# A change to a kernel

A Trainium2 kernel in Tile. Each change is traced through the code before it is run; then its result is given, and at the end why.

## The inputs

From the reference program:

~~~python
D_MODEL = 1024
BATCH = 1
SEQ = 512
DEPTH = 1
DEC_BATCH = 8
DEC_SEQ = 8
PAST_LEN = 4096
PAGE_SIZE = 128
N_META = 16
CHUNK = 64
CONV_W = 4
RMS_EPS = 1e-6
GDN_HEADS = 4
GDN_DK = 128
GDN_DV = 128
GDN_WIDTH = GDN_HEADS * GDN_DV
GDN_CONV_DIM = GDN_HEADS * (2 * GDN_DK + GDN_DV)
MLSTM_HEADS = 4
MLSTM_DK = 128
MLSTM_DV = 128
MLSTM_WIDTH = MLSTM_HEADS * MLSTM_DV
MLSTM_CONV_DIM = 2 * MLSTM_HEADS * MLSTM_DK
IN_SPLITS = (GDN_HEADS * GDN_DK, GDN_HEADS * GDN_DK, GDN_HEADS * GDN_DV, GDN_HEADS, GDN_HEADS, GDN_HEADS * GDN_DV,
             MLSTM_HEADS * MLSTM_DK, MLSTM_HEADS * MLSTM_DK, MLSTM_HEADS * MLSTM_DV, MLSTM_HEADS, MLSTM_HEADS, MLSTM_HEADS * MLSTM_DV,
             D_MODEL, D_MODEL)
N_IN = 2 * (GDN_HEADS * (2 * GDN_DK + 2 * GDN_DV + 2)) + 2 * D_MODEL
PEER_HEADS = 8
N_KEYS = 128
N_EXPERTS = N_KEYS * N_KEYS
PEER_TOPK = 16
PEER_DQ = 256
KEY_HALF = PEER_DQ // 2
PEER_BLOCK = 128
kernel_name = 'hybrid_gdn_mlstm_peer_step'
~~~

The reference program's inputs, by name, type and shape:

~~~text
x_prompt: float32 [1, 512, 1024]
x_sample: float32 [8, 8, 1024]
state_gdn_S: float32 [1, 8, 4, 128, 128]
state_gdn_conv: float32 [1, 8, 3, 1536]
state_mlstm_C: float32 [1, 8, 4, 128, 128]
state_mlstm_n: float32 [1, 8, 4, 128]
state_mlstm_m: float32 [1, 8, 4]
state_mlstm_conv: float32 [1, 8, 3, 1024]
meta_tokens: float32 [16, 1024]
norm_mix: float32 [1, 1024]
w_in: float32 [1, 1024, 6160]
conv_gdn: float32 [1, 4, 1536]
gdn_a_log: float32 [1, 4]
gdn_dt_bias: float32 [1, 4]
gdn_out_norm: float32 [1, 128]
conv_mlstm: float32 [1, 4, 1024]
mlstm_i_bias: float32 [1, 4]
mlstm_f_bias: float32 [1, 4]
mlstm_out_norm: float32 [1, 4, 128]
w_branch: float32 [1, 1024, 1024]
w_out: float32 [1, 1024, 1024]
norm_ffn: float32 [1, 1024]
peer_w_query: float32 [1, 1024, 2048]
peer_sub_keys: float32 [1, 8, 2, 128, 128]
peer_u: float32 [1, 16384, 1024]
peer_v: float32 [1, 16384, 1024]
norm_final: float32 [1024]
~~~

## The kernel

This version passes the check below. Parts that the changes do not touch are left out, as marked.

~~~python
# ... lines 1 to 3 stand in the diff
import concourse.tile as tile
from concourse import mybir
F32 = mybir.dt.float32
F32R = mybir.dt.float32r
BF = mybir.dt.bfloat16
F16 = mybir.dt.float16
I32 = mybir.dt.int32
U32 = mybir.dt.uint32
U8 = mybir.dt.uint8
AF = mybir.ActivationFunctionType
ALU = mybir.AluOpType
AX = mybir.AxisListType
PSUM = bass.MemoryType.PSUM
DRAM = bass.MemoryType.DRAM
P = 128
D = 1024
KC = D // P
NMETA = 16
LP = 528
NB, LS = 8, 8
T = LP + NB * LS
HT = T // 2
# ... lines 26 to 33 left out
NT = T - NMETA
PH = 8
NK = 128
TOPK = 16
SEG = [(256, NT - 256), (0, 256)]
NG = 128
ND = NT - NG
SEGD = [(0, ND)]
TBLK = [(t, min(P, ND - t)) for t in range(0, ND, P)]
GSC = 2.0 ** 15
TB = 16
TG = 8
NCAND = 8 * TOPK + 8
# ... lines 47 to 57 stand in the diff
    f = {}
    f["ident"] = np.eye(P)
    f["ones"] = np.ones((P, P))
    f["iota"] = np.broadcast_to(np.arange(P)[None, :], (P, P))
    f["maskp"] = np.where(s <= c, 0.0, NEG)
# ... lines 63 to 66 left out
    f["blks"] = ((s // LS == c // LS) & (s < 64) & (c < 64)) * 1.0
# ... lines 68 to 90 left out
PAR = {}
# ... lines 92 to 98 left out
class Net:
    def __init__(self, tc, I, O, dbg=None):
        self.tc, self.nc, self.I, self.O, self.dbg = tc, tc.nc, I, O, dbg or {}
        self.Sg = self.Cm = None
    def pool(self, name, bufs=1, **kw):
        return self.tc.tile_pool(name=name, bufs=bufs, **kw)
    def split(self, hi, lo, src, eng=None):
        self.last_hi = self.nc.scalar.activation(hi, src, AF.Copy)
        self.last_lo = (eng or self.nc.vector).tensor_sub(lo, src, hi.bitcast(F32))
    def mm3(self, out, wh, wl, xh, xl, start, stop):
        mm = self.nc.tensor.matmul
        mm(out, wh, xh, start=start, stop=False)
        mm(out, wh, xl, start=False, stop=False)
        self.last_mm = mm(out, wl, xh, start=False, stop=stop)
    def weights(self, src, n=KC, lo=None, pool=None):
        nc = self.nc
        raw = self.wraw.tile([P, n, P], F32, name="wr", tag="wr")
        self.last_raw = nc.sync.dma_start(raw, src)
        hi = self.whl.tile([P, n, P], F32R, name="wh", tag="wh")
        wl = self.whl.tile([P, n, P], F32R, name="wl", tag="wl")
        self.split(hi, wl, raw, lo)
        return hi, wl
    def rsqrt(self, v, work, tags=("rsq", "rst"), behind=None, **kw):
        nc = self.nc
        r = work.tile(list(v.shape), F32, name="rsq", tag=tags[0], **kw)
        t = work.tile(list(v.shape), F32, name="rst", tag=tags[1], **kw)
        root = nc.scalar.activation(r, v, AF.Sqrt)
        if behind is not None:
            self.after(root, behind)
        nc.vector.reciprocal(r, r)
        nc.vector.tensor_mul(t, r, r)
        nc.vector.tensor_mul(t, t, v)
        nc.vector.tensor_scalar(t, t, -0.5, 1.5, op0=ALU.mult, op1=ALU.add)
        nc.vector.tensor_mul(v, r, t)
    def rms_row(self, src, n, ps, pss, work):
        nc = self.nc
        row = ps.tile([1, 512], F32, name="rmsrow", tag="rmsbc")
# ... lines 136 to 140 left out
    def rms_add(self, row, src, k, work, bufs=2):
        nc = self.nc
        if k == 0:
            self.sqs = q = work.tile(list(src.shape), F32, name="rmssum", tag="rmssum", bufs=1)
        else:
            q = work.tile(list(src.shape), F32, name="rmssq", tag="rmssq", bufs=bufs)
        nc.scalar.activation(q, src, AF.Square)
        n = KC - 3
        if 0 < k <= n:
            nc.gpsimd.tensor_add(self.sqs, self.sqs, q)
        if k >= n:
            self.last_mm = nc.tensor.matmul(row, self.c("ones")[:, :1], q if k > n else self.sqs, start=k == n, stop=k == KC - 1)
    def rms_end(self, row, n, col, t, work):
# ... lines 154 to 156 left out
        rw = work.tile([1, n], F32, name="rmsrw", tag="rmsrw")
# ... lines 158 to 164 left out
        if nf < nb:
            nc.vector.memset(r, 1.0)
            w = n - nf * P
            nc.vector.tensor_scalar(r[:w, nf:], col[:w, nf:], 1.0 / D, EPS, op0=ALU.mult, op1=ALU.add)
        nc.vector.tensor_scalar(r[:, :nf], col[:, :nf], 1.0 / D, EPS, op0=ALU.mult, op1=ALU.add)
        self.rsqrt(r, work)
        for b in range(nb):
            w = min(P, n - b * P)
            nc.tensor.matmul(t[:, b * P:b * P + w], r[:w, b:b + 1].to_broadcast([w, P]), self.c("ident")[:w, :w],
                             start=True, stop=True)
        return t[:, :n]
    def c(self, name):
        o, w = CCOL[name]
        return self.cst0[:, o:o + w] if o < C0 else self.cst[:, o - C0:o - C0 + w]
# ... lines 179 to 181 left out
    def build(self):
        tc, nc, I, O = self.tc, self.nc, self.I, self.O
        self.right = ExitStack()
        with self.pool("const") as cp, self.pool("wraw", 3) as self.wraw, self.pool("whl", 2) as self.whl, \
                self.pool("spill", space=DRAM) as self.dp:
            self.cst0 = cp.tile([P, C0], F32, name="cst0")
# ... lines 188 to 200 stand in the diff
                self.gg = yp.tile([P, PH * TOPK], F32, name="gg")
                self.ga = yp.tile([P, PH * TOPK], F32, name="ga")
                with self.pool("x2") as xp:
# ... lines 204 to 213 stand in the diff
        self.xnl = [self.xp.tile([P, T], F32R, name=f"xnl{k}") for k in range(KC)]
        self.rb = self.xp.tile([P, T], F32, name="rb")
        with self.pool("nin", 1) as wp, self.pool("ninw", 3) as w2:
            one = wp.tile([P, 1], F32, name="one")
            nc.vector.memset(one, 1.0)
            nc.scalar.activation(one, one, AF.Copy)
            x = [wp.tile([P, T], F32, name=f"x{k}") for k in range(KC)]
            nc.scalar.dma_start(self.par0, I["par"][:, :PAR0])
            w0 = self.weights(I["w_in"][0])
            for k in range(KC):
                nc.sync.dma_start(x[k], I["xT"][:, k, :])
            for k in range(KC):
                g = self.p("norm_mix")[:, k:k + 1]
                nc.scalar.activation(self.xnh[k], x[k], AF.Copy, scale=g)
                nc.vector.scalar_tensor_tensor(self.xnl[k], x[k], g, self.xnh[k].bitcast(F32), op0=ALU.mult, op1=ALU.subtract)
            acc = [self.in_chunk(0, w0)]
            nc.sync.dma_start(self.cst0, I["cst"][:, :C0])
            nb = (T + P - 1) // P
            v = wp.tile([P, nb], F32, name="ss")
            nc.vector.memset(v, 1.0)
            for b in range(nb):
                n = min(P, T - b * P)
                t = w2.tile([P, D], F32, name="xt", tag="xt")
# ... lines 237 to 249 left out
                    nc.tensor.matmul(t[:, o:o + n], v[:n, b:b + 1].to_broadcast([n, P]), self.c("ident")[:n, :n], start=True, stop=True)
# ... lines 251 to 258 left out
    def in_chunk(self, i, w=None, o=0):
        wh, wl = w or self.weights(self.I["w_in"][i])
        ps = [self.pacc.tile([P, 512], F32, name=f"acc{j}", tag="acc") for j in range(2)]
        n = (T - o) // 2
        for k in range(KC):
            for j in range(2):
                sl = slice(o + j * n, o + (j + 1) * n)
                self.mm3(ps[j][:, :n], wh[:, k, :], wl[:, k, :], self.xnh[k][:, sl], self.xnl[k][:, sl], k == 0, k == KC - 1)
        return ps
    def conv_chunk(self, i, g, h, sq=None, ps=None):
        nc = self.nc
        ps = ps or self.in_chunk(i)
# ... lines 271 to 302 left out
    def load(self, g, bi, name, bufs=2):
# ... lines 304 to 309 left out
        cp, ps = self.colp, self.pmx
        w = cp.tile([P, KC, 16], F32, name="wsc")
        nc.sync.dma_start(w, self.I["w_sc"])
        wh = cp.tile([P, KC, 16], F32R, name="wsch")
        wl = cp.tile([P, KC, 16], F32R, name="wscl")
        self.split(wh, wl, w)
        row = cp.tile([16, T], F32, name="scrow", tag="rows", bufs=2)
# ... lines 317 to 322 left out
        pst = ps.tile([P, NBL, 16], F32, name="psc", tag="mx")
        for bi, (s0, n) in enumerate(BLK):
            nc.tensor.transpose(pst[:n, bi, :], row[:, s0:s0 + n], self.c("ident")[:16, :16])
# ... lines 326 to 328 left out
        for lo, hi, n in ((0, 1, 16), (1, 5, 128), (5, 6, 64)):
# ... lines 330 to 338 left out
        nc.scalar.activation(e, e, AF.Exp, scale=-1.0)
# ... lines 340 to 366 left out
        for lo, hi, n, tri, tot in ((0, 1, 16, "trip", "ones"), (1, 5, P, "trip", "ones"), (5, 6, 64, "tris", "blks")):
# ... lines 368 to 388 left out
        for dst, src in ((lf, gl[:, :, 4:8]), (li, logi)):
# ... lines 390 to 394 left out
                    nc.tensor.transpose(pr[:, o:o + n], src[:n, bi, :], self.c("ident")[:n, :n])
# ... lines 396 to 408 left out
            nc.tensor.transpose(pm[:, bi, :], m[:, s0:s0 + P], self.c("ident")[:H, :H])
# ... lines 410 to 412 left out
        for lo, hi, sel in ((0, 1, "selm"), (1, 5, "selp"), (5, 6, "sels")):
# ... lines 414 to 439 left out
        nc.scalar.activation(self.emx, mc, AF.Exp, scale=-1.0)
        rh = cp.tile([P, 3, H, NB], F32, name="rh")
        last = self.c("last64x8")[:64, None, :].to_broadcast([64, H, NB])
# ... lines 443 to 452 left out
        row = cp.tile([16, T], F32, name="catrow", tag="rows", bufs=2)
# ... lines 454 to 457 left out
                nc.tensor.transpose(pr[:, o:o + n], cat[:n, b0, :], self.c("ident")[:n, :n])
# ... lines 459 to 471 left out
            self.nc.tensor.transpose(t[:n, h, :], x4[:, h, sl], self.c("ident"))
        return t
    def ck(self, name, shape, bufs=2, dt=F32):
# ... lines 475 to 490 left out
        pt = self.pmx.tile([P, H, P], F32, name="pfin", tag="mx")
        for h in range(H):
            nc.tensor.transpose(pt[:, h, :n], on[:n, h, :], self.c("ident")[:n, :n])
# ... lines 494 to 498 left out
        mm = nc.tensor.matmul
        s0, n = BLK[bi]
        sl = slice(0, n)
        samp = bi == NBL - 1
        first = bi == 0
# ... lines 504 to 521 left out
        X = self.ck("X", [P, H, P])
        idb = self.c("ident")[:n, None, :n].to_broadcast([n, H, n])
# ... lines 524 to 531 left out
            pz = self.pmx.tile([P, H, P], F32, name="pz", tag="mx")
# ... lines 533 to 540 left out
            py = self.pmx.tile([P, H, P], F32, name="py", tag="mx")
# ... lines 542 to 549 left out
        pt = self.tok(k4, sl, n)
# ... lines 551 to 555 left out
        pt = self.tok(v4, sl, n)
# ... lines 557 to 559 left out
            pw = self.pmx.tile([P, H, P], F32, name="pw", tag="mx")
# ... lines 561 to 620 left out
        on = self.ck("on", [P, H, P])
# ... lines 622 to 644 left out
        mm = nc.tensor.matmul
        s0, n = BLK[bi]
        sl = slice(0, n)
        samp = bi == NBL - 1
        first = bi == 0
# ... lines 650 to 660 left out
        pt = self.tok(k4, sl, n)
        kw = self.ck("ke", [P, H, P])
        nc.vector.tensor_tensor(kw[:n], pt[:n], self.colb(self.wk_[:, bi, :], n), op=ALU.mult)
        pt = self.tok(v4, sl, n)
# ... lines 665 to 717 left out
        on = self.ck("on", [P, H, P])
# ... lines 719 to 726 left out
        ps = self.in_chunk(i, o=o)
# ... lines 728 to 736 left out
    def mixers(self):
        tc, nc, I, O = self.tc, self.nc, self.I, self.O
        with self.pool("col") as self.colp, self.pool("wk") as self.wk, \
                self.pool("pacc", 4, space=PSUM) as self.pacc, self.pool("pmx", 4, space=PSUM) as self.pmx, ExitStack() as ck:
            acc = self.first_chunks()
# ... lines 742 to 776 left out
    def branches(self):
# ... lines 778 to 780 left out
        for c in range(KC):
            t = op.tile([P, NT], F32, name="oraw", tag="ld", bufs=3)
            nc.sync.dma_start(t, self.spo[c // H][:, c % H, NMETA:])
            oh.append(op.tile([P, NT], F32R, name=f"oh{c}"))
            ol.append(op.tile([P, NT], F32R, name=f"ol{c}"))
            self.split(oh[c], ol[c], t)
    def merge(self):
        tc, nc, I = self.tc, self.nc, self.I
        oh, ol = self.o
        with self.pool("mg") as mp, self.pool("mw", 2) as wp, \
                self.pool("mps", 4, space=PSUM) as ps, self.pool("mps2", 1, space=PSUM) as ps2, self.pool("mps3", 1, space=PSUM) as ps3:
            mh = [mp.tile([P, NT], F32R, name=f"mh{c}") for c in range(KC)]
            ml = [mp.tile([P, NT], F32R, name=f"ml{c}") for c in range(KC)]
            for d in range(KC):
                wh, wl = self.weights(I["w_br"][d])
                sg = []
                for g in range(2):
                    t = wp.tile([P, NT], F32, name=f"sg{g}", tag=f"sg{g}")
                    nc.sync.dma_start(t, self.spl[8 + 2 * g + d // H][:, d % H, NMETA:])
                    sg.append(t)
                for o, w in SEG:
                    pa = [ps.tile([P, 512], F32, name="pbr", tag="ps") for _ in range(2)]
                    for g in range(2):
                        for k in range(H):
                            self.mm3(pa[g][:, :w], wh[:, H * g + k, :], wl[:, H * g + k, :], oh[H * g + k][:, o:o + w],
                                     ol[H * g + k][:, o:o + w], k == 0, k == H - 1)
                    for g in range(2):
                        v = sg[g][:, o:o + w]
                        nc.vector.tensor_tensor(v, v, pa[g][:, :w], op=ALU.mult)
# ... lines 810 to 815 stand in the diff
                    nc.sync.dma_start(x[:, :w], I["xT"][:, e, NMETA + o:NMETA + o + w])
                    po = ps.tile([P, 512], F32, name="po", tag="ps")
                    wh, wl = self.weights(I["w_out"][e])
                    for k in range(KC):
# ... lines 820 to 825 stand in the diff
        for k in range(KC):
            t = wp.tile([P, w], F32, name="xnt", tag="xnt")
            nc.vector.scalar_tensor_tensor(t, self.y[k][:, o:o + w], self.p(gain)[:, k:k + 1], rs, op0=ALU.mult, op1=ALU.mult)
            sink(k, t)
    def ffn_sink(self, o, w, ps):
        nc = self.nc
        hold = {}
        def sink(k, t):
            self.split(self.x2h[k][:, o:o + w], self.x2l[k][:, o:o + w], t)
            if o + w == NT:
                for x, (dst, v) in enumerate(((self.xt, t[:, w - NG:]), (self.yt, self.y[k][:, ND:]))):
                    if k % 4 == 0:
                        hold[x] = ps.tile([P, 4, P], F32, name=f"xtp{x}", tag=f"xtp{x}")
                    nc.tensor.transpose(hold[x][:, k % 4, :], v, self.c("ident"))
                    if k % 4 == 3:
                        nc.scalar.activation(dst[:, (k - 3) * P:(k + 1) * P], hold[x].rearrange("p a b -> p (a b)"), AF.Copy)
        return sink
    def top16(self, src, n, sv, si, work):
        nc = self.nc
        nc.vector.max(sv[:n, 0:8], src)
        nc.vector.max_index(si[:n, 0:8], sv[:n, 0:8], src)
        t = work.tile([P, src.shape[-1]], F32, name="mr", tag=f"mr{src.shape[-1]}")
# ... lines 848 to 881 stand in the diff
                    for x, (b, t0, n) in enumerate(here):
                        nc.scalar.activation(sc[:n, x, :], pc[:n, x, :], AF.Copy)
                        self.top16(sc[:n, x, :], n, sv[:, b, c // 2, c % 2, :], si[:, b, c // 2, c % 2, :], wp)
                prev = None
                for c in range(2 * PH):
                    wh, wl = self.weights(I["w_q"][c], lo=nc.gpsimd)
                    q = wp.tile([P, 320], F32, name="qT", tag="qT")
                    pq = self.pz.tile([P, 512], F32, name="pq", tag="acc")
                    for k in range(KC):
                        self.mm3(pq[:, :w], wh[:, k, :], wl[:, k, :], self.x2h[k][:, o:o + w], self.x2l[k][:, o:o + w],
                                 k == 0, k == KC - 1)
                    nc.scalar.activation(q[:, :w], pq[:, :w], AF.Copy)
# ... lines 894 to 946 stand in the diff
        nc.vector.tensor_scalar(au[:n], ti[:n], 4, None, op0=ALU.logical_shift_right)
        nc.vector.tensor_scalar(bu[:n], ti[:n], 15, None, op0=ALU.bitwise_and)
        a, r, t = small("ra"), small("rb"), small("rt")
        nc.vector.tensor_copy(a[:n], au[:n])
        nc.vector.tensor_copy(r[:n], bu[:n])
# ... lines 952 to 965 stand in the diff
                nc.vector.tensor_add(e[:n, :, :w, :], e[:n, :, :w, :], e[:n, :, w:2 * w, :])
# ... lines 967 to 1027 stand in the diff
        self.gstep += 1
        run, r = divmod(s, GL)
        nrun = PH * TOPK // GL
# ... lines 1031 to 1136 stand in the diff
            for k in range(KC):
# ... lines 1138 to 1147 stand in the diff
    A = {}
    h = np.concatenate([f("meta_tokens"), f("x_prompt")[0], f("x_sample").reshape(NB * LS, D)], axis=0)
    A["x"] = h
    A["xT"] = h.T.reshape(KC, P, T).transpose(1, 0, 2)
# ... lines 1152 to 1155 left out
    qa, ka, va, a, b, za, qb, kb, vb, ib, fb, ob, ga, gb = (w[:, offs[i]:offs[i + 1]] for i in range(14))
    A["w_in"] = chunks(np.concatenate([qa, ka, va, qb, kb, vb, za, ob, ga, gb], axis=1))
    A["w_sc"] = np.concatenate([a, b, ib, fb], axis=1).reshape(KC, P, 16).transpose(1, 0, 2)
# ... lines 1159 to 1161 left out
    A["keys"] = f("peer_sub_keys")[0].transpose(3, 0, 1, 2).reshape(P, 2 * PH, NK)
    A["ur"] = f("peer_u")[0]
    A["u"] = f("peer_u")[0].reshape(NK, NK, KC, P).transpose(1, 3, 2, 0)
    A["v"] = f("peer_v")[0].reshape(NK, NK, KC, P).transpose(1, 0, 2, 3)
    par = np.zeros((P, NPAR), np.float32)
    def put(n, v):
        o, wd = PAR[n]
# ... lines 1169 to 1207 left out
def kernel(**inputs):
# ... lines 1209 to 1212 left out
    I = {k: nc.dram_tensor("in_" + k, v.shape, mybir.dt.from_np(v.dtype), kind="ExternalInput").ap() for k, v in arrays.items()}
    O = {k: nc.dram_tensor("out_" + k, v, F32, kind="ExternalOutput").ap() for k, v in OUTS.items()}
# ... lines 1215 to 1218 left out
~~~

## The check

Each version is built for the chip and then run in the instruction-level simulator with its race detector on. The run must end, and the outputs must be finite and agree with the reference within bounds. A version can fail by a data race, a semaphore race, a deadlock, NaN or inf, wrong values, a read of memory that it has not written, or a refusal by the build. The simulator fills memory that was never written with NaN and refuses most reads of bytes that still belong to an earlier tile. Tile gives a tile its slot at its first write; tiles of one tag take their slots in the order in which the code first writes them, while other ready work may be reordered; a deadlock over slots is found when the kernel is built.

## Change 1, to the kernel above

~~~diff
--- before.py
+++ after.py
@@ -1,3 +1,4 @@
+from collections import deque
 from contextlib import ExitStack
 import numpy as np
 import concourse.bass as bass
@@ -47,11 +48,13 @@
 JG = 8
 WB = 4
 KEEP = 16
-GJ0 = 10
-GJ1 = 5
 OLD = 11
-SEL0, SELJ, SLDJ, SCJ, SCL = 4, 7, 1, 2.4, 2
 GL = 16
+NP = NK // 2
+HALF = 4.7
+WL, MUL = 1.2, 1.1
+GU, GV = 1.3, 1.3
+GQ0, GQ1, GTAIL = 0.5, 2.0, 3
 def consts():
     s = np.arange(P)[:, None]
     c = np.arange(P)[None, :]
@@ -188,13 +191,13 @@
             self.par0 = cp.tile([P, PAR0], F32, name="par0")
             self.spl = [self.dp.tile([P, H, T], F32, name=f"spl{g}") for g in range(12)]
             self.spo = [self.dp.tile([P, H, T], F32, name=f"spo{g}") for g in range(2)]
+            self.yd = self.dp.tile([P, KC, ND], F32, name="yd")
             with self.pool("const1") as c1, self.pool("xn") as self.xp:
                 self.cst = c1.tile([P, CST.shape[1] - C0], F32, name="cst")
                 self.lvl = c1.tile([P, LVL.shape[1]], U8, name="lvl")
                 self.par = c1.tile([P, NPAR - PAR0], F32, name="par")
                 self.mixers()
             with self.pool("y") as yp:
-                self.y = [yp.tile([P, NT], F32, name=f"y{k}") for k in range(KC)]
                 self.xt = yp.tile([P, D], F32, name="xt")
                 self.yt = yp.tile([P, D], F32, name="yt")
                 self.gi = yp.tile([P, 2, PH * TOPK], I32, name="gi")
@@ -204,10 +207,23 @@
                     self.x2h = [xp.tile([P, NT], F32R, name=f"x2h{k}") for k in range(KC)]
                     self.x2l = [xp.tile([P, NT], F32R, name=f"x2l{k}") for k in range(KC)]
                     self.merge()
-                    self.gp, self.zp = (self.right.enter_context(self.pool(n, 3, side="right")) for n in ("gat", "gzp"))
-                    self.route()
+                    self.scored()
+                    self.first = len(nc.cur_bb.bb.instructions)
+                    self.hidden()
                 self.experts()
                 self.right.close()
+                self.in_order(self.first)
+    def in_order(self, first):
+        last = {}
+        for i in self.nc.cur_bb.bb.instructions[first:]:
+            e = i.engine
+            if e not in (mybir.EngineType.PE, mybir.EngineType.DVE, mybir.EngineType.Activation, mybir.EngineType.SP):
+                continue
+            if e in last:
+                self.tc.add_manual_dep(i, last[e].name,
+                                       mybir.DependencyInfo(mybir.DependencyClass.NoSync, mybir.DependencyReason.DATA),
+                                       reason="order")
+            last[e] = i
     def first_chunks(self):
         nc, I = self.nc, self.I
         self.xnh = [self.xp.tile([P, T], F32R, name=f"xnh{k}") for k in range(KC)]
@@ -810,6 +826,8 @@
                 nc.vector.tensor_add(sg[0], sg[0], sg[1])
                 self.split(mh[d], ml[d], sg[0])
             self.right.close()
+            yp = self.right.enter_context(self.pool("yacc", side="right"))
+            self.y = [yp.tile([P, NT], F32, name=f"y{k}") for k in range(KC)]
             for o, w in SEG:
                 for e in range(KC):
                     x = wp.tile([P, NT], F32, name="xr", tag="ld")
@@ -820,6 +838,9 @@
                         self.mm3(po[:, :w], wh[:, k, :], wl[:, k, :], mh[k][:, o:o + w], ml[k][:, o:o + w], k == 0, k == KC - 1)
                     nc.vector.tensor_tensor(self.y[e][:, o:o + w], x[:, :w], po[:, :w], op=ALU.add)
                 self.norm(o, w, "norm_ffn", self.ffn_sink(o, w, ps3), ps2, ps2, wp)
+            for k in range(KC):
+                nc.sync.dma_start(self.yd[:, k, :], self.y[k][:, :ND])
+            self.right.close()
     def norm(self, o, w, gain, sink, ps, ps1, wp):
         nc = self.nc
         rs = self.rms_row([v[:, o:o + w] for v in self.y], w, ps, ps1, wp)
@@ -848,34 +869,33 @@
         nc.vector.match_replace(t[:n], sv[:n, 0:8], src, NEG)
         nc.vector.max(sv[:n, 8:16], t[:n])
         nc.vector.max_index(si[:n, 8:16], sv[:n, 8:16], t[:n])
-    def route(self):
+    def scored(self):
         tc, nc, I = self.tc, self.nc, self.I
         mm = nc.tensor.matmul
-        self.wd = self.dp.tile([ND // TB, P, NK, TB], F32, name="wd")
-        self.gz = [self.dp.tile([P, ND], F32, name=f"gz{j}") for j in range(NK - KEEP)]
-        blks = [(ND, NG)] + TBLK
-        nblk = len(blks)
-        self.gstep = 0
-        self.dves, self.acts = [], []
-        with self.pool("acc", 4, space=PSUM) as self.pz, self.pool("rps", 4, space=PSUM) as ps, ExitStack() as tmp:
-            rp, wp = (tmp.enter_context(self.pool(n, b)) for n, b in (("rt", 1), ("rw", 2)))
-            keys = rp.tile([P, 2 * PH, NK], F32, name="keys")
+        self.blks = [(ND, NG)] + TBLK
+        nblk = len(self.blks)
+        self.tmp, self.psu = ExitStack(), ExitStack()
+        self.pz, self.ps = (self.psu.enter_context(self.pool(n, 4, space=PSUM)) for n in ("acc", "rps"))
+        rp = self.rp = self.tmp.enter_context(self.pool("rt", 1))
+        self.iob = rp.tile([P, NK], F16, name="iob")
+        nc.vector.tensor_copy(self.iob, self.c("iota"))
+        self.idb = rp.tile([P, P], BF, name="idb")
+        nc.vector.tensor_copy(self.idb, self.c("ident"))
+        self.io16 = rp.tile([P, TOPK, TOPK], BF, name="io16")
+        nc.vector.tensor_copy(self.io16, self.c("iota")[:, :TOPK, None].to_broadcast([P, TOPK, TOPK]))
+        self.sv = rp.tile([P, nblk, PH, 2, TOPK], F32, name="sv")
+        self.si = rp.tile([P, nblk, PH, 2, TOPK], U32, name="si")
+        self.ijg = rp.tile([P, 4, ND], F16, name="ijg")
+        sv, si = self.sv, self.si
+        self.up = self.right.enter_context(self.pool("uw", 4, side="right"))
+        self.raws, self.ws, self.zs, self.as_ = {}, {}, {}, {}
+        with self.pool("keys", 1) as kp, self.pool("qw", 2) as wp:
+            keys = kp.tile([P, 2 * PH, NK], F32, name="keys")
             nc.sync.dma_start(keys, I["keys"])
-            iob = rp.tile([P, NK], F16, name="iob")
-            nc.vector.tensor_copy(iob, self.c("iota"))
-            idb = rp.tile([P, P], BF, name="idb")
-            nc.vector.tensor_copy(idb, self.c("ident"))
-            io16 = rp.tile([P, TOPK, TOPK], BF, name="io16")
-            nc.vector.tensor_copy(io16, self.c("iota")[:, :TOPK, None].to_broadcast([P, TOPK, TOPK]))
-            sv = rp.tile([P, nblk, PH, 2, TOPK], F32, name="sv")
-            si = rp.tile([P, nblk, PH, 2, TOPK], U32, name="si")
-            iT = rp.tile([P, ND], F16, name="iT")
-            jT = rp.tile([P, ND], F16, name="jT")
-            gT = [rp.tile([P, ND], F16, name=f"g{x}T") for x in range(2)]
             for o, w in SEG:
-                here = [(b, t0, n) for b, (t0, n) in enumerate(blks) if o <= t0 < o + w]
+                here = [(b, t0, n) for b, (t0, n) in enumerate(self.blks) if o <= t0 < o + w]
                 def scores(c, q):
-                    pc = ps.tile([P, 3, NK], F32, name="psc", tag="ps")
+                    pc = self.ps.tile([P, 3, NK], F32, name="psc", tag="ps")
                     sc = wp.tile([P, 3, NK], F32, name="sc", tag="sc", bufs=12)
                     for x, (b, t0, n) in enumerate(here):
                         self.after(mm(pc[:n, x, :], q[:, t0 - o:t0 - o + n], keys[:, c, :], start=True, stop=True), self.last_mm)
@@ -894,53 +914,30 @@
                     if prev:
                         scores(*prev)
                     prev = (c, q)
+                if o == 0:
+                    for s in range(2):
+                        self.fetch(s)
+                        self.hi(s)
+                        self.lo(s)
                 scores(*prev)
-            todo, at = [], SEL0
-            for b, (t0, n) in enumerate(blks):
-                todo.append((at, self.select, (b, t0, n, sv, si, io16, wp)))
-                at += SELJ
-                if b:
-                    todo.append((at, self.selected, (iT, jT, gT, idb, wp, ps)))
-                    at += SLDJ
-                for tb in range(t0 // TB, (t0 + n) // TB if b else 0):
-                    todo.append((at, self.onehots, (tb, iob, iT, jT, gT, wp)))
-                    todo.append((at + SCL, self.scatter, (tb, wp, ps)))
-                    at += SCJ
-            self.pe_at = self.act_at = None
-            for j in range(NK):
-                if j == NK - KEEP:
-                    assert not todo
-                    tmp.close()
-                    self.kp, self.wp, self.ap = (self.right.enter_context(self.pool(n, b, side="right"))
-                                                 for n, b in (("keep", 1), ("wj", 2), ("ah", 3)))
-                    self.keep = [self.kp.tile([P, ND], F32, name=f"gz{i}") for i in range(j, NK)]
-                z = self.hidden(j, GJ0)
-                if j >= NK - JG:
-                    self.gates(j - NK + JG)
-                if j < NK - KEEP:
-                    nc.sync.dma_start(self.gz[j], z)
-                while todo and todo[0][0] <= j:
-                    _, f, a = todo.pop(0)
-                    f(*a)
-    def select(self, b, t0, n, sv, si, io16, wp):
-        nc = self.nc
+    def select(self, b):
+        nc, wp, sv, si = self.nc, self.wp, self.sv, self.si
+        t0, n = self.blks[b]
         s0, s1 = sv[:n, b, :, 0, :], sv[:n, b, :, 1, :]
         cd = wp.tile([P, PH, NCAND], F32, name="cand", tag="cand", bufs=1)
         nc.vector.tensor_tensor(cd[:n, :, :P].rearrange("p h (a b) -> p h a b", a=8),
                                 s0[:, :, :8, None].to_broadcast([n, PH, 8, TOPK]),
                                 s1[:, :, None, :].to_broadcast([n, PH, 8, TOPK]), op=ALU.add)
         nc.vector.tensor_tensor(cd[:n, :, P:], s0[:, :, 8:], s1[:, :, 0:1].to_broadcast([n, PH, 8]), op=ALU.add)
+        yield 1.5
         tv = wp.tile([P, PH, TOPK], F32, name="tv", tag="tv")
         ti = wp.tile([P, PH, TOPK], U32, name="ti", tag="ti")
         for h in range(PH):
             self.top16(cd[:n, h, :], n, tv[:, h, :], ti[:, h, :], wp)
+            yield 1.45
         g = wp.tile([P, PH, TOPK], F32, name="gate", tag="gate")
         nc.vector.tensor_tensor(g[:n], tv[:n], tv[:n, :, 0:1].to_broadcast([n, PH, TOPK]), op=ALU.subtract)
-        self.after(nc.scalar.activation(g[:n], g[:n], AF.Exp), self.act_at)
-        sm = wp.tile([P, PH], F32, name="gsum", tag="gsum")
-        nc.vector.tensor_reduce(sm[:n], g[:n], axis=AX.X, op=ALU.add)
-        nc.vector.reciprocal(sm[:n], sm[:n])
-        nc.vector.tensor_tensor(g[:n], g[:n], sm[:n, :, None].to_broadcast([n, PH, TOPK]), op=ALU.mult)
+        nc.scalar.activation(g[:n], g[:n], AF.Exp)
         def small(name, dt=BF):
             return wp.tile([P, PH, TOPK], dt, name=name, tag=name)
         au, bu = small("au", U32), small("bu", U32)
@@ -952,14 +949,17 @@
         nc.vector.scalar_tensor_tensor(t[:n], a[:n], 8.0, r[:n], op0=ALU.is_ge, op1=ALU.mult)
         nc.vector.tensor_add(a[:n], a[:n], t[:n])
         nc.vector.tensor_sub(r[:n], r[:n], t[:n])
+        yield 1.9
         out = []
         for x, rank in enumerate((a, r)):
             sb = small(f"sb{x}")
             nc.vector.tensor_copy(sb[:n], si[:n, b, :, x, :])
             e = wp.tile([P, PH, TOPK, TOPK], BF, name="eq", tag="eq", bufs=1)
             nc.vector.tensor_tensor(e[:n], rank[:n, :, None, :].to_broadcast([n, PH, TOPK, TOPK]),
-                                    io16[:n, None].to_broadcast([n, PH, TOPK, TOPK]), op=ALU.is_equal)
+                                    self.io16[:n, None].to_broadcast([n, PH, TOPK, TOPK]), op=ALU.is_equal)
+            yield 1.5
             nc.vector.tensor_tensor(e[:n], e[:n], sb[:n, :, :, None].to_broadcast([n, PH, TOPK, TOPK]), op=ALU.mult)
+            yield 2.3
             w = TOPK
             while w > 1:
                 w //= 2
@@ -967,61 +967,102 @@
             v = small(f"ix{x}")
             nc.vector.tensor_copy(v[:n], e[:n, :, 0, :])
             out.append(v.rearrange("p h k -> p (h k)"))
+            yield 1.8
+        sm = wp.tile([P, PH], F32, name="gsum", tag="gsum")
+        nc.vector.tensor_reduce(sm[:n], g[:n], axis=AX.X, op=ALU.add)
+        nc.vector.reciprocal(sm[:n], sm[:n])
+        nc.vector.tensor_tensor(g[:n], g[:n], sm[:n, :, None].to_broadcast([n, PH, TOPK]), op=ALU.mult)
         g = g.rearrange("p h k -> p (h k)")
         if b == 0:
             for x in range(2):
                 nc.vector.scalar_tensor_tensor(self.gi[:, x, :], out[x], float(NK), out[1 - x], op0=ALU.mult, op1=ALU.add)
             nc.vector.tensor_copy(self.gg, g)
-        self.sel = (t0, n, *out, g)
-    def selected(self, iT, jT, gT, idb, wp, ps):
-        nc = self.nc
-        t0, n, i, j, g = self.sel
-        for v, dst in ((i, iT), (j, jT)):
-            pt = ps.tile([P, P], BF, name="pti", tag="ps")
-            self.after(nc.tensor.transpose(pt[:, :n], v[:n], idb[:n, :n]), self.pe_at)
-            nc.vector.tensor_copy(dst[:, t0:t0 + n], pt[:, :n])
-        pt = ps.tile([P, P], F32, name="ptg", tag="ps")
-        self.after(nc.tensor.transpose(pt[:, :n], g[:n], self.c("ident")[:n, :n]), self.pe_at)
-        gs = wp.tile([P, P], F32, name="gs", tag="gs")
-        nc.vector.tensor_scalar(gs[:, :n], pt[:, :n], GSC, None, op0=ALU.mult)
+        self.sel[b] = (*out, g)
+        yield 1.0
+    def turned(self, b):
+        nc, ps = self.nc, self.ps
+        t0, n = self.blks[b]
+        i, j, g = self.sel[b]
+        pt = [ps.tile([P, P], BF, name="pti", tag="ps") for _ in range(2)]
+        for p, v in zip(pt, (i, j)):
+            nc.tensor.transpose(p[:, :n], v[:n], self.idb[:n, :n])
+        pg = ps.tile([P, P], F32, name="ptg", tag="ps")
+        nc.tensor.transpose(pg[:, :n], g[:n], self.c("ident")[:n, :n])
+        self.sel[b] = (*pt, pg)
+    def taken(self, b):
+        nc = self.nc
+        t0, n = self.blks[b]
+        i, j, g = self.sel[b]
+        sl = slice(t0, t0 + n)
+        for x, p in enumerate((i, j)):
+            nc.vector.tensor_copy(self.ijg[:, x, sl], p[:, :n])
+        gs = self.wp.tile([P, P], F32, name="gs", tag="gs")
+        nc.vector.tensor_scalar(gs[:, :n], g[:, :n], GSC, None, op0=ALU.mult)
+        nc.vector.tensor_copy(self.ijg[:, 2, sl], gs[:, :n])
+        nc.vector.tensor_sub(gs[:, :n], gs[:, :n], self.ijg[:, 2, sl])
+        nc.vector.tensor_copy(self.ijg[:, 3, sl], gs[:, :n])
+        self.spread(t0 // TG)
+        yield 1.3
+    def spread(self, q):
+        if q in self.rep:
+            return
+        r = self.rep[q] = self.wp.tile([P, 4, TG, 8], F16, name="rep8", tag="rep8")
+        self.nc.scalar.activation(r, self.ijg[:, :, q * TG:(q + 1) * TG, None].to_broadcast([P, 4, TG, 8]), AF.Copy)
+    def onehots(self, q, last):
+        nc = self.nc
+        N8, E8 = NK // 8, 8
+        if not last:
+            self.spread(q + 1)
+        r = self.rep[q]
+        io = self.iob.rearrange("p (n e) -> p n e", e=E8)[:, None].to_broadcast([P, TG, N8, E8])
+        oh = [self.wp.tile([P, TG, N8, E8], F16, name=f"oh{x}", tag=f"oh{x}") for x in range(4)]
+        def rb(x):
+            return r[:, x, :, None, :].to_broadcast([P, TG, N8, E8])
+        nc.vector.tensor_tensor(oh[0], io, rb(0), op=ALU.is_equal)
+        nc.vector.tensor_tensor(oh[1], io, rb(1), op=ALU.is_equal)
         for x in range(2):
-            d = gT[x][:, t0:t0 + n]
-            nc.vector.tensor_copy(d, gs[:, :n])
-            if x < 1:
-                nc.vector.tensor_sub(gs[:, :n], gs[:, :n], d)
-    def onehots(self, tb, iob, iT, jT, gT, wp):
-        nc = self.nc
-        N8, E8 = NK // 8, 8
-        self.oh = []
-        for tg in range(TB // TG):
-            t0 = tb * TB + tg * TG
-            r = wp.tile([P, 4, TG, E8], F16, name="rep8", tag="rep8")
-            for x, v in enumerate((iT, jT, *gT)):
-                nc.vector.tensor_copy(r[:, x], v[:, t0:t0 + TG, None].to_broadcast([P, TG, E8]))
-            io = iob.rearrange("p (n e) -> p n e", e=E8)[:, None].to_broadcast([P, TG, N8, E8])
-            oh = [wp.tile([P, TG, N8, E8], F16, name=f"oh{x}", tag=f"oh{x}") for x in range(4)]
-            def rb(x):
-                return r[:, x, :, None, :].to_broadcast([P, TG, N8, E8])
-            nc.vector.tensor_tensor(oh[0], io, rb(0), op=ALU.is_equal)
-            nc.vector.tensor_tensor(oh[1], io, rb(1), op=ALU.is_equal)
-            for x in range(2):
-                nc.vector.tensor_tensor(oh[2 + x], oh[1], rb(2 + x), op=ALU.mult)
-            self.oh.append(oh)
-    def scatter(self, tb, wp, ps):
-        nc = self.nc
-        st = wp.tile([P, NK, TB], F32, name="wst", tag="wst")
-        for tg, oh in enumerate(self.oh):
-            for t4 in range(TG // 4):
-                pw = ps.tile([P, 4, NK], F32, name="pw", tag="ps")
-                for u in range(4):
-                    t = t4 * 4 + u
-                    for x in range(2):
-                        self.after(nc.tensor.matmul(pw[:, u, :], oh[0][:, t], oh[2 + x][:, t], start=x == 0, stop=x == 1),
-                                   self.pe_at)
-                o = tg * TG + t4 * 4
-                ev = nc.scalar.activation(st[:, :, o:o + 4], pw.rearrange("p t j -> p j t"), AF.Copy, scale=1.0 / GSC)
-                self.after(ev, self.act_at)
-        nc.sync.dma_start(self.wd[tb], st)
+            nc.vector.tensor_tensor(oh[2 + x], oh[1], rb(2 + x), op=ALU.mult)
+        self.later(2, self.scatter, q, oh)
+        yield 2.75
+    def scatter(self, q, oh):
+        nc = self.nc
+        if q % 2 == 0:
+            self.st = self.wp.tile([P, NK, TB], F32, name="wst", tag="wst")
+        st = self.st
+        pws = []
+        for t4 in range(TG // 4):
+            pw = self.ps.tile([P, 4, NK], F32, name="pw", tag="ps")
+            for u in range(4):
+                t = t4 * 4 + u
+                for x in range(2):
+                    nc.tensor.matmul(pw[:, u, :], oh[0][:, t], oh[2 + x][:, t], start=x == 0, stop=x == 1)
+            pws.append(pw)
+        self.later(1, self.stored, q, st, pws)
+    def stored(self, q, st, pws):
+        nc = self.nc
+        for t4, pw in enumerate(pws):
+            o = q % 2 * TG + t4 * 4
+            nc.scalar.activation(st[:, :, o:o + 4], pw.rearrange("p t j -> p j t"), AF.Copy, scale=1.0 / GSC)
+        if q % 2:
+            nc.sync.dma_start(self.wd[q // 2], st)
+    def route(self):
+        nblk = len(self.blks)
+        def hot(b):
+            t0, n = self.blks[b]
+            q0, q1 = t0 // TG, (t0 + n) // TG
+            for q in range(q0, q1):
+                yield from self.onehots(q, q == q1 - 1)
+        yield from self.select(0)
+        self.gready = True
+        for b in range(1, nblk):
+            yield from self.select(b)
+            self.later(0, self.turned, b)
+            if b > 1:
+                yield from hot(b - 1)
+            else:
+                yield 8.0
+            yield from self.taken(b)
+        yield from hot(nblk - 1)
     def gather(self):
         nc = self.nc
         s = self.gstep
@@ -1031,106 +1072,192 @@
         seq = [("u", 0)] + [x for k in range(1, nrun) for x in (("u", k), ("v", k - 1))] + [("v", nrun - 1)]
         kind, k = seq[run]
         c = k * GL + r
+        sl = slice(k * GL, (k + 1) * GL)
         t = self.gp.tile([P, D], F32, name="gr", tag="gr")
         x = 0 if kind == "u" else 1
         src = self.I["v"].rearrange("j i k d -> (j i) (k d)") if x else self.I["ur"]
-        dma = nc.gpsimd.indirect_dma_start(out=t, out_offset=None, in_=src,
-                                           in_offset=bass.IndirectOffsetOnAxis(ap=self.gi[:, x, c:c + 1], axis=0))
+        nc.gpsimd.indirect_dma_start(out=t, out_offset=None, in_=src,
+                                     in_offset=bass.IndirectOffsetOnAxis(ap=self.gi[:, x, c:c + 1], axis=0))
         if kind == "u":
-            dve = nc.vector.scalar_tensor_tensor(t, t, 1.0, self.xt, op0=ALU.mult, op1=ALU.mult, accum_out=self.ga[:, c:c + 1])
+            nc.vector.scalar_tensor_tensor(t, t, 1.0, self.xt, op0=ALU.mult, op1=ALU.mult, accum_out=self.ga[:, c:c + 1])
             if r == GL - 1:
-                sl = slice(k * GL, (k + 1) * GL)
                 nc.scalar.activation(self.ga[:, sl], self.ga[:, sl], AF.Gelu)
-                nc.vector.tensor_mul(self.ga[:, sl], self.ga[:, sl], self.gg[:, sl])
-        else:
-            dve = nc.vector.scalar_tensor_tensor(self.yt, t, self.ga[:, c:c + 1], self.yt, op0=ALU.mult, op1=ALU.add)
-        self.dves.append(dve)
-        return dma
+            return GU
+        if r == 0:
+            nc.vector.tensor_mul(self.ga[:, sl], self.ga[:, sl], self.gg[:, sl])
+        nc.vector.scalar_tensor_tensor(self.yt, t, self.ga[:, c:c + 1], self.yt, op0=ALU.mult, op1=ALU.add)
+        return GV
     def gather_out(self):
         nc = self.nc
         t = self.gp.tile([P, D], F32, name="gr", tag="gr")
         v = self.gp.tile([P, 1], F32, name="gv", tag="gv", bufs=1)
         nc.vector.scalar_tensor_tensor(t, self.yt, 1.0, self.yt, op0=ALU.mult, op1=ALU.mult, accum_out=v)
         nc.vector.tensor_scalar(v, v, 1.0 / D, EPS, op0=ALU.mult, op1=ALU.add)
-        self.rsqrt(v, self.gp, behind=self.last_hi)
+        self.rsqrt(v, self.gp, bufs=1)
         nc.vector.scalar_tensor_tensor(t, self.yt, v, self.gf, op0=ALU.mult, op1=ALU.mult)
         nc.sync.dma_start(self.O["yg"], t)
     def after(self, ins, anchor):
         self.tc.add_manual_dep(ins.ins, anchor.ins.name,
                                mybir.DependencyInfo(mybir.DependencyClass.NoSync, mybir.DependencyReason.DATA), reason="order")
-    def paced(self, ins, u, n):
-        while self.gstep < min(1.0, (u + 1) / (n - GJ1)) * 2 * PH * TOPK:
-            self.after(self.gather(), ins)
-    def hidden(self, j, g0):
-        nc = self.nc
-        wh, wl = self.weights(self.I["u"][j], lo=nc.gpsimd)
-        if j >= g0:
-            self.paced(self.last_lo, j - g0, 2 * NK - g0)
-        z = self.zp.tile([P, ND], F32, name="gz", tag="gz") if j < NK - KEEP else self.keep[j - NK]
-        for o, w in SEGD:
-            p = self.pz.tile([P, 512], F32, name="pz", tag="acc")
-            for k in range(KC):
-                self.mm3(p[:, :w], wh[:, k, :], wl[:, k, :], self.x2h[k][:, o:o + w], self.x2l[k][:, o:o + w], k == 0, k == KC - 1)
-            self.act_at = nc.scalar.activation(z[:, o:o + w], p[:, :w], AF.Gelu)
-            self.acts.append(self.act_at)
-        self.pe_at = self.last_mm
-        return z
+    def later(self, halves, f, *a):
+        self.due.append((self.half + halves, f, a))
+    def run_due(self):
+        now = [x for x in self.due if x[0] <= self.half]
+        self.due = [x for x in self.due if x[0] > self.half]
+        for _, f, a in now:
+            f(*a)
+    def fill(self, us):
+        self.credit += us
+        while self.credit > 0:
+            if self.gready and self.gcred >= 1 and self.gstep < 2 * PH * TOPK:
+                self.gcred -= 1
+                self.credit -= self.gather()
+                continue
+            c = next(self.routing, None) if self.routing else None
+            if c is None:
+                self.routing = None
+                self.credit = min(self.credit, 0.0)
+                return
+            self.credit -= c
+    def fetch(self, s):
+        if s < 2 * NK:
+            raw = self.raws[s] = (self.wraw if s % 7 < 3 else self.whl).tile([P, KC, P], F32, name="wr", tag=("wr", "wr", "wr", "wh", "wh", "wl", "wl")[s % 7])
+            self.nc.sync.dma_start(raw, self.I["u"][s] if s < NK else self.I["v"][(s - NK - KEEP) % NK])
+    def fetchz(self, k):
+        if NP + KEEP // 2 <= k < 2 * NP:
+            z = self.zs[k] = self.zp.tile([P, 2, ND], F32, name="gz", tag="gz")
+            self.nc.sync.dma_start(z, self.gz[k - NP - KEEP // 2])
+    def hi(self, s):
+        if s < 2 * NK:
+            w = self.up.tile([P, KC, P], F32R, name="uh", tag="uh")
+            self.nc.scalar.activation(w, self.raws[s], AF.Copy)
+            self.ws[s] = [w, None]
+    def lo(self, s):
+        if s < 2 * NK:
+            w = self.ws[s][1] = self.up.tile([P, KC, P], F32R, name="ul", tag="ul")
+            self.nc.vector.tensor_sub(w, self.raws.pop(s), self.ws[s][0].bitcast(F32))
+    def hidden(self):
+        tc, nc, I = self.tc, self.nc, self.I
+        self.wd = self.dp.tile([ND // TB, P, NK, TB], F32, name="wd")
+        self.gz = [self.dp.tile([P, 2, ND], F32, name=f"gz{j}") for j in range(NP - KEEP // 2)]
+        self.gstep, self.gcred, self.gready = 0, 0.0, False
+        self.half, self.credit, self.due, self.sel, self.rep = 0, 0.0, [], {}, {}
+        self.gp, self.zp = (self.right.enter_context(self.pool(n, b, side="right")) for n, b in (("gat", 5), ("gzp", 3)))
+        self.wp = self.tmp.enter_context(self.pool("rw", 2))
+        self.routing = self.route()
+        for s in range(2, 7):
+            self.fetch(s)
+        todo = None
+        for k in range(NP):
+            if k == NP - KEEP // 2:
+                assert self.routing is None and not self.due
+                self.tmp.close()
+                self.kp, self.wjp, self.ap = (self.right.enter_context(self.pool(n, b, side="right"))
+                                              for n, b in (("keep", 1), ("wj", 2), ("ah", 2)))
+            kept = k >= NP - KEEP // 2
+            z = self.kp.tile([P, 2, ND], F32, name=f"gk{k}") if k >= NP - KEEP // 2 + 3 else self.zp.tile([P, 2, ND], F32, name="gz", tag="gz")
+            if kept:
+                self.zs[k + KEEP // 2] = z
+            for h in range(2):
+                self.half = 2 * k + h
+                p = self.pz.tile([P, 512], F32, name="pz", tag="acc")
+                wh, wl = self.ws.pop(self.half)
+                for c in range(KC):
+                    self.mm3(p[:, :ND], wh[:, c, :], wl[:, c, :], self.x2h[c][:, :ND], self.x2l[c][:, :ND], c == 0, c == KC - 1)
+                if todo:
+                    nc.scalar.activation(*todo, AF.Gelu)
+                    if h == 0 and not last_kept:
+                        nc.sync.dma_start(self.gz[k - 1], last_z)
+                todo = (z[:, h], p[:, :ND])
+                self.gcred += GQ0 if self.routing else GQ1
+                self.fetch(self.half + 7)
+                self.hi(self.half + 2)
+                self.run_due()
+                if k + 1 < NP or h:
+                    self.fill(HALF - WL)
+                else:
+                    self.prepare(NP)
+                self.lo(self.half + 2)
+                if h == 0:
+                    self.fetchz(k + 3)
+                self.gates(2 * k + h - NK + JG)
+            last_z, last_kept = z, kept
+        nc.scalar.activation(*todo, AF.Gelu)
+        self.psu.close()
     def gates(self, s):
+        if not 0 <= s < NK:
+            return
         g, p = divmod(s, JG)
-        if p == 0 and s < NK:
-            self.wj = self.wp.tile([P, ND // TB, JG, TB], F32, name="wj", tag="wj")
+        if p == 0:
+            self.wj.append(self.wjp.tile([P, ND // TB, JG, TB], F32, name="wj", tag="wj")) if g else None
+            if g == 0:
+                self.wj = [self.wjp.tile([P, ND // TB, JG, TB], F32, name="wj", tag="wj")]
         b, j = p * WB, (g * JG - KEEP) % NK
-        if b < ND // TB and s < NK:
-            self.after(self.nc.sync.dma_start(self.wj[:, b:b + WB].rearrange("p b j t -> p b (j t)"),
-                                              self.wd[b:b + WB, :, j:j + JG, :].rearrange("b p j t -> p b (j t)")), self.last_raw)
+        if b < ND // TB:
+            self.nc.sync.dma_start(self.wj[g][:, b:b + WB].rearrange("p b j t -> p b (j t)"),
+                                   self.wd[b:b + WB, :, j:j + JG, :].rearrange("b p j t -> p b (j t)"))
+    def prepare(self, k):
+        nc = self.nc
+        if k >= 2 * NP:
+            return
+        s = 2 * (k - NP)
+        z = self.zs.pop(k)
+        wj = self.wj[s // JG][:, :, s % JG:s % JG + 2, :].rearrange("p a j b -> p j a b")
+        zv = z.rearrange("p j (a b) -> p j a b", b=TB)
+        nc.vector.tensor_tensor(zv, zv, wj, op=ALU.mult)
+        ah = self.ap.tile([P, 2, ND], F32R, name="ah", tag="ah")
+        nc.scalar.activation(ah, z, AF.Copy)
+        self.fill(HALF - WL - MUL)
+        def rest():
+            al = self.ap.tile([P, 2, ND], F32R, name="al", tag="al")
+            nc.vector.tensor_sub(al, z, ah.bitcast(F32))
+            self.as_[k] = (ah, al)
+        self.later(1, rest)
     def experts(self):
         tc, nc, I = self.tc, self.nc, self.I
-        ap = self.ap
+        self.half += 1
+        self.run_due()
         with self.pool("ew", 1) as wp, self.pool("ey", 1, space=PSUM) as yps:
             py = [yps.tile([P, 512], F32, name=f"py{d}") for d in range(KC)]
             py = py[4:] + py[:4]
             self.gf = wp.tile([P, D], F32, name="gf")
-            nc.sync.dma_start(self.gf, I["gain"].to_broadcast([P, D]))
-            last = []
-            dve, act = self.dves[-3:], self.acts[-2:]
-            for s in range(NK):
-                j = (s - KEEP) % NK
-                if s % JG == 0:
-                    wj = self.wj
-                if s < KEEP:
-                    z = self.keep[s]
-                else:
-                    z = self.zp.tile([P, ND], F32, name="gz", tag="gz")
-                    nc.sync.dma_start(z, self.gz[j])
-                vh, vl = self.weights(I["v"][j], lo=nc.gpsimd)
-                self.gates(s + JG)
-                self.paced(self.last_lo, NK - GJ0 + s, 2 * NK - GJ0)
-                zv = z.rearrange("p (a b) -> p a b", b=TB)
-                mul = nc.vector.tensor_tensor(zv, zv, wj[:, :, j % JG, :], op=ALU.mult)
-                if s < 2:
-                    self.after(mul, dve[s])
-                ah = ap.tile([P, ND], F32R, name="ah", tag="ah")
-                al = ap.tile([P, ND], F32R, name="al", tag="al")
-                self.split(ah, al, z)
-                if s < 2:
-                    self.after(self.last_hi, act[s])
-                if s < NK - 2:
+            self.y = [wp.tile([P, ND], F32, name=f"yr{k}") for k in range(KC)]
+            rate = (2 * PH * TOPK - self.gstep) / (2 * (NP - GTAIL))
+            for k in range(NP, 2 * NP):
+                ah, al = self.as_.pop(k)
+                for h in range(2):
+                    self.half = 2 * k + h
+                    wh, wl = self.ws[self.half]
+                    if k < 2 * NP - 1:
+                        for d in range(KC):
+                            self.mm3(py[d][:, :ND], wh[:, d, :], wl[:, d, :], ah[:, h], al[:, h], self.half == NK, False)
+                    self.gcred += rate
+                    self.fetch(self.half + 7)
+                    self.hi(self.half + 2)
+                    if h == 0:
+                        self.fetchz(k + 3)
+                        self.prepare(k + 1)
+                    else:
+                        self.run_due()
+                        self.fill(HALF - WL - MUL)
+                    self.lo(self.half + 2)
+                    self.gates(self.half - NK + JG)
+                if k == NP + 4:
+                    nc.sync.dma_start(self.gf, I["gain"].to_broadcast([P, D]))
                     for d in range(KC):
-                        self.mm3(py[d][:, :ND], vh[:, d, :], vl[:, d, :], ah, al, s == 0, False)
-                else:
-                    last.append((vh, vl, ah, al))
+                        nc.sync.dma_start(self.y[d], self.yd[:, d, :])
+            while self.gstep < 2 * PH * TOPK:
+                self.gather()
             self.gather_out()
             row, col, t = py[0][:1, :ND], py[1], py[2]
             for d in range(KC + 2):
                 if d < KC:
-                    for x, (vh, vl, ah, al) in enumerate(last):
-                        self.mm3(py[d][:, :ND], vh[:, d, :], vl[:, d, :], ah, al, False, x == 1)
-                    v = self.y[d][:, :ND]
-                    nc.vector.tensor_add(v, v, py[d][:, :ND])
+                    for h in range(2):
+                        w = self.ws[2 * NK - 2 + h]
+                        self.mm3(py[d][:, :ND], w[0][:, d, :], w[1][:, d, :], ah[:, h], al[:, h], False, h == 1)
+                    nc.vector.tensor_add(self.y[d], self.y[d], py[d][:, :ND])
                 if d >= 2:
-                    mm = self.last_mm
-                    self.rms_add(row, self.y[d - 2][:, :ND], d - 2, wp, 3)
-                    self.after(self.last_mm, mm)
+                    self.rms_add(row, self.y[d - 2], d - 2, wp, 3)
             rs = self.rms_end(row, ND, col, t, wp)
             rb = wp.tile([P, ND], F32, name="rb")
             nc.scalar.activation(rb, rs, AF.Copy)
@@ -1138,10 +1265,10 @@
                 g = self.p("norm_final")[:, k:k + 1]
                 o = wp.tile([P, ND], F32, name="yo", bufs=KC)
                 if k in (2, 6):
-                    nc.scalar.activation(o, self.y[k][:, :ND], AF.Copy, scale=g)
+                    nc.scalar.activation(o, self.y[k], AF.Copy, scale=g)
                     nc.gpsimd.tensor_mul(o, o, rb)
                 else:
-                    nc.vector.scalar_tensor_tensor(o, self.y[k][:, :ND], g, rs, op0=ALU.mult, op1=ALU.mult)
+                    nc.vector.scalar_tensor_tensor(o, self.y[k], g, rs, op0=ALU.mult, op1=ALU.mult)
                 nc.sync.dma_start(self.O["y"][:, k, :], o)
 def layouts(x):
     f = lambda n: np.asarray(x[n])
~~~

### Trace

1. Hunks in diff order.
- Constants: pacing numbers replace the old schedule (`HALF=4.7, WL=1.2, GQ0=0.5, GU=GV=1.3`); `deque` is imported.
- `build`: adds DRAM tile `yd`; `route` becomes `scored` then `hidden`; adds `in_order`, which chains every PE, DVE, Activation and SP instruction to its predecessor.
- `merge`: `y` moves to a right-side pool and is stored to `yd`.
- `scored`: pools `acc` and `rps` (4 PSUM banks each), `rt`, `uw` (4).
- `select`, `turned`, `taken`, `spread`, `onehots`, `scatter`, `stored`, `route`: generators with costs; tags `ps`, `rep8`, `oh0..3`, `wst`.
- `gather`, `fill`, `later`, `run_due`: pacing.
- `fetch`, `fetchz`, `hi`, `lo`, `hidden`: weights held in tags wr/wh/wl/uh/ul; `z` in pairs.
- `gates`, `prepare`, `experts`: `wj`, `ah`, `al`, reloaded `y`.

2. Weight slots. `fetch(s)` cycles seven slots by `s % 7`: 3 wr, 2 wh, 2 wl, matching pools of 3 and 2. At half h, `fetch(h+7)` reuses the slot of raw h, last read by `lo(h)` at half h-2. `hi(h+2)` takes the `uh` slot of h-2, read by matmuls two halves earlier. Both waits point backwards in program order, so they close.

3. Order of experts. `fetch(128)` reads `v[(128-128-16)%128] = v[112]`. `zs[k+8]` at k=56 is `zs[64]`, the hidden pair 112 and 113. `fetchz(72)` reads `gz[0]`, and 127 reads `gz[55]`, the last of 56 tiles. The indices agree. `zp` tiles 56 to 58 stay in its three slots; `fetchz(72)` comes at k=69, after `rest` for 64. This closes.

4. The forced order. `in_order` calls `add_manual_dep(i, last[e].name, ...)`, in the argument order of `after`: `i` follows `last[e]`. Hence Activation, DVE and PE each run in exactly the code's order, and any slot whose release lies later in that order can form a cycle. Slots needing attention: `ps` (4), `oh` (2), `rep8` (2, from `self.pool("rw", 2)` default).

5. Banks under `ps`. `turned(b)` writes three tiles (two `pti`, one `ptg`), read only by `taken(b)`. In `route`, for b > 1, `hot(b-1)` with 16 `onehots` runs between them. So three of four banks are held and `scatter`, which writes two `pw` tiles, has one. `pw1` must then wait for `stored` to read `pw0`, which is queued by `later(1, ...)` for the next half. Is this only slow, or can it block?

6. One `onehots` per half, q at half n. DVE `onehots(q)` needs the `oh` slot of q-2, so needs `scatter(q-2)` at half n, hence ACT `stored(q-2)` at n+1. ACT `spread(q+1)` at n needs the `rep8` slot of q-1, so DVE `onehots(q-1)`, hence `scatter(q-3)` and `stored(q-3)` at n in `run_due`, which precedes `fill`. The Gelu at n+1 needs matmuls issued before the scatter. No cycle with single steps.

7. Two in one half. Say q17 at n-2, q18 at n-1, q19 and q20 at n, with the three banks held. `onehots(20)` first calls `spread(21)`, whose `rep8` slot is that of 19, read by DVE `onehots(19)`. That one writes the `oh` slots of 17, so waits for all of `scatter(17)`, emitted at n. Its `pw1` waits for `stored(17)`, emitted on ACT at n+1, after `spread(21)` in the forced order. That is a closed loop. Does the pacing ever give a double?

8. Credit by hand. Each half adds `HALF - WL` = 3.5. A `select` costs 1.5 + 8·1.45 + 1.9 + 2·(1.5+2.3+1.8) + 1.0 = 27.2. `gcred` gains 0.5 per half, and gathers cost 1.3 each, for u and v alike.
- Half 0: 3.5 → 2.0 → 0.55 → -0.9. Half 7: select(0) ends, `gready` is set on the next `next`.
- Halves 8 and 9 spend the saved gathers (3 and 2).
- Half 18: `yield 8.0` leaves -7.6; half 21: taken(1).
- Half 31: select(2) ends, credit 0.3, q0 runs and leaves -2.45; `turned(2)` runs at 32.
- Halves 32 to 46: q1 to q15, one each (half 46: 2.45 → -0.3). Half 47: taken(2), select(3) begins.
- Half 56: select(3) ends at -0.3. Half 57: 3.2, gather 1.9, q16 → -0.85, and `turned(3)` queued; it runs at 58.
- Half 58: 2.65, q17 → -0.1. Half 59: 3.4, gather 2.1, q18 → -0.65.
- Half 60: 2.85, q19 → 0.1, still positive, so q20 → -2.65.

9. Check of the total at half 60 after q19: income 61·3.5 = 213.5. Spent: 30 gathers 39.0, four selects 108.8, wait 8.0, two takens 2.6, twenty onehots 55.0, sum 213.4. The remainder 0.1 is positive, far above float rounding, so the double is real.

10. State at half 60. The banks of `turned(3)` are held until `taken(3)`, which follows q31 on DVE. `run_due` emits `scatter(17)` and `stored(16)`; the latter frees the single bank, `pw0(17)` takes it, `pw1(17)` has none. q20 lies in block 2 (q16 to q31), so `last` is false and `self.spread(q + 1)` writes a new tile for 21. ACT `spread(21)` ← DVE `onehots(19)` ← PE `scatter(17)` second group ← ACT `stored(17)` at half 61 ← ACT `spread(21)`. No engine can move, and the other bank holders wait behind DVE. The 8 PSUM banks, as the Trainium skill's PSUM page counts them, are all given to `acc` and `rps`. This is a deadlock over slots.

11. Gate loads, a later place. `gates(6)` loads `wj[:, 24:28]` (ND//TB = 28) at half 126, as the last statement of the loop body. `self.prepare(NP)` runs earlier in that same half and multiplies by all 28 blocks of `wj[0]`. The same recurs at k=67, where `prepare(68)` precedes `gates(14)`. So even without the cycle, a DVE read would meet unwritten bytes.

12. Remaining: `yd` is written for all 8 k in `merge` and read into `yr` at k=68 before the final adds, so this closes. The space total cannot be formed, since line 26 to 33 constants and several pools are left out.

13. Weighing. The slot cycle at half 60 follows from printed constants on any schedule that obeys `in_order`, and it is met while the kernel is built. The early read of `wj` is equally certain but is reached only in the simulator. The forecast is a deadlock, with the unwritten read second.

Verdict before the run: it deadlocks (chance of passing: 3 in 100).

### Result

The version deadlocked.

~~~text
DeadlockException: Deadlock detected!
Tile gr_12812 (needed by I-12815, InstDMACopy from kernel.py::1079) is waiting for a slot of tag 'gr' (without tag= or offset=, a tile's tag is its name) of pool 'gat' (bufs=5); all of that tag's slots are held by gr_12125, gr_12260, gr_12394, gr_12528, gr_12679.
Tile rep8_12061 (needed by I-12062, InstActivation from kernel.py::1010) is waiting for a slot of tag 'rep8' (without tag= or offset=, a tile's tag is its name) of pool 'rw' (bufs=2); all of that tag's slots are held by rep8_11987, rep8_12051.
Tile oh0_12053 (needed by I-12057, InstTensorTensor from kernel.py::1021) is waiting for a slot of tag 'oh0' (without tag= or offset=, a tile's tag is its name) of pool 'rw' (bufs=2); all of that tag's slots are held by oh0_11923, oh0_11989.
Tile pw_12040 (needed by I-12041, InstMatmult from kernel.py::1038) is waiting for a slot of tag 'ps' of pool 'rps' (bufs=4); all of that tag's slots are held by ptg_11919, pti_11915, pti_11916, pw_12031.
If the tiles on a line above must be live at the same time, raise bufs= for their tag or give some of them another tag.
  line 1342, in kernel: with tile.TileContext(nc) as tc:
~~~

## Trying a fix

Steps 5 to 10 found it: ptg_11919, pti_11915, pti_11916 and pw_12031 hold the `ps` slots; pw_12040 lacks one, stalling oh0_12053 and rep8_12061; gr_12812 is collateral. Repair: read `turned` promptly through `taken`, spreading later. Step 11's early `wj` reads need `gates` before `prepare`.

~~~diff
--- before.py
+++ after.py
@@ -1002,6 +1002,4 @@
         nc.vector.tensor_sub(gs[:, :n], gs[:, :n], self.ijg[:, 2, sl])
         nc.vector.tensor_copy(self.ijg[:, 3, sl], gs[:, :n])
-        self.spread(t0 // TG)
-        yield 1.3
     def spread(self, q):
         if q in self.rep:
@@ -1012,4 +1010,5 @@
         nc = self.nc
         N8, E8 = NK // 8, 8
+        self.spread(q)
         if not last:
             self.spread(q + 1)
@@ -1058,9 +1057,10 @@
             yield from self.select(b)
             self.later(0, self.turned, b)
+            self.later(2, self.taken, b)
             if b > 1:
                 yield from hot(b - 1)
             else:
                 yield 8.0
-            yield from self.taken(b)
+            yield 1.3
         yield from hot(nblk - 1)
     def gather(self):
@@ -1174,4 +1174,5 @@
                 self.hi(self.half + 2)
                 self.run_due()
+                self.gates(2 * k + h - NK + JG)
                 if k + 1 < NP or h:
                     self.fill(HALF - WL)
@@ -1181,5 +1182,4 @@
                 if h == 0:
                     self.fetchz(k + 3)
-                self.gates(2 * k + h - NK + JG)
             last_z, last_kept = z, kept
         nc.scalar.activation(*todo, AF.Gelu)
@@ -1235,4 +1235,5 @@
                     self.fetch(self.half + 7)
                     self.hi(self.half + 2)
+                    self.gates(self.half - NK + JG)
                     if h == 0:
                         self.fetchz(k + 3)
@@ -1242,5 +1243,4 @@
                         self.fill(HALF - WL - MUL)
                     self.lo(self.half + 2)
-                    self.gates(self.half - NK + JG)
                 if k == NP + 4:
                     nc.sync.dma_start(self.gf, I["gain"].to_broadcast([P, D]))
~~~

`taken` now follows `turned` by one half and precedes the block's first `scatter`, so four banks serve each scatter; `scatter(q)` needs only `stored(q-2)`, even around the double at half 60. Credits total the same, so routing ends near half 106, before the assertion at half 112. Both `prepare` calls now find all 28 blocks of `wj`. Left-out lines and a fault that the deadlock hid remain the main risk. Chance of passing: 70 in 100.

The patched version passed the check.

The run confirms that the patched version builds and passes the check; it was not run on a chip. The patch cures the slot loop: `taken` frees the three banks before the scatters of `hot(b - 1)` begin. It gives up the early `spread` of a block's first group, and charges `taken`'s 1.3 away from where it issues. The `gates` hunks were not tested alone. That routing ends near half 106 is arithmetic, not a reading.

## Why change 1 failed

The rule is Tile's slot rule, stated with the check: a tile gets its slot at its first write. When all slots of its tag are held, and every release depends, directly or through other engines, on an instruction that a forced order places after the waiting one, no slot ever comes free. Before the change, `selected` copied each transpose out in the call that made it, `scatter` read each `pw` in the same loop, and no `in_order` fixed the engines' order.

On a chip. The build stops while the instructions are being ordered, so no program exists and nothing reaches a chip.

The trace in hindsight. Steps 5, 7, 8, 9 and 10 decided it, and the patched version agrees: with the banks released early, the double at half 60 may stay.

Step 1, "chains every PE, DVE, Activation and SP instruction", is false: `instructions[first:]` starts at `hidden()`. Step 6, "`scatter(q-3)` and `stored(q-3)` at n", is false for the first: with q-3 at n-3 and `later(2, ...)`, it is emitted at n-1. Step 1 also lists `turned`, `spread`, `scatter` and `stored` under "generators with costs"; they hold no `yield` and are plain functions, called directly or through `later`. None of these changes the cycle.

Step 11 is sound from the code, but no run showed it: the first run stopped at the build, and the patched version already issues each `gates` load before the `prepare` of the same half. Step 12 rightly leaves the space total open, since it rests on left-out lines.

To carry over. When a change fixes each engine's instruction order and paces work by credit, follow each slot wait through all the engines to what frees the slot, and check that the chain never reaches an instruction placed later on the waiting engine. A half that issues two steps is a good place to look first. Count the PSUM slots that long-held tiles take from the same tag.
